# A hybrid RWKV and stick-breaking attention block with convolutional gated FFN

A Trainium2 kernel in Tile, and a series of changes to it. Each change is traced through the code, then its result is given.

The kernel normalises 512 prompt and 32 sample tokens into 16 high and low float32r tile pairs, and `project` multiplies them by split weights into two-bank PSUM tiles. For each of eight head pairs, `rwkv_prep` builds the decayed operands, `rwkv_amat` inverts the chunk matrices, and `rwkv_chain`, coded after the next `rwkv_prep`, runs nine chunks and stores the result in `ocat`. Stick-breaking attention follows with the same one-step skew between `attn_prep` and `attn_main`, and then the output projection and the gated FFN with a three-tap convolution. The scheduler inserts the semaphores from tile accesses. Tiles of one tag share a fixed number of slots and are first written in code order, while other ready work may move ahead.

## The kernel

This version passes the check below.

~~~python
from contextlib import ExitStack
import concourse.bass as bass
import concourse.tile as tile
from concourse import mybir
from concourse._compat import with_exitstack
from concourse.masks import make_identity
F32 = mybir.dt.float32
F32R = mybir.dt.float32r
BF16 = mybir.dt.bfloat16
AF = mybir.ActivationFunctionType
ALU = mybir.AluOpType
PSUM = bass.MemoryType.PSUM
DRAM = bass.MemoryType.DRAM
P = 128
DM = 2048
SEQ = 512
DEC = 32
PAST = 256
T = SEQ + DEC
HT = T // 2
KB = DM // P
DFF = 5632
NFF = DFF // P
NH = 16
NP = 8
HD = 64
C = 64
NC_ = 9
TW = NC_ * C
RMS_EPS = 1e-6
LNX_EPS = 1e-5 * HD
NEG = -1.0e30
KAPPA = 0.6065306597126334
LN2 = 0.6931471805599453
HALVES = [slice(0, HT), slice(HT, T)]
@with_exitstack
def hymba_step(ctx: ExitStack, tc: tile.TileContext, A: dict, O: dict):
    nc = tc.nc
    dma = nc.sync.dma_start
    act = nc.scalar.activation
    V = nc.vector
    G = nc.gpsimd
    uid = [0]
    def nm(s):
        uid[0] += 1
        return f"{s}_{uid[0]}"
    cst = ctx.enter_context(tc.tile_pool(name="cst", bufs=1))
    xp = ctx.enter_context(tc.tile_pool(name="xp", bufs=KB))
    wp = ctx.enter_context(tc.tile_pool(name="wp", bufs=2))
    pj = ctx.enter_context(tc.tile_pool(name="pj", bufs=2, space=PSUM))
    sp_ = ctx.enter_context(tc.tile_pool(name="sps", bufs=2, space=PSUM))
    dr = ctx.enter_context(tc.tile_pool(name="dr", bufs=1, space=DRAM))
    def ps1(tag="pa"):
        return sp_.tile([P, 512], F32, tag=tag, name=nm(tag))
    def mm(tok, out, lhsT, rhs, start, stop):
        i = nc.tensor.matmul(out, lhsT, rhs, start=start, stop=stop, skip_group_check=True)
        tc.stamp_issue_order_token(i.ins, tok)
        return i
    def tr(tok, out, in_, ident):
        i = nc.tensor.transpose(out, in_, ident)
        tc.stamp_issue_order_token(i.ins, tok)
        return i
    SETS = {AF.Exp: "natural_log_exp_and_others", AF.Ln: "natural_log_exp_and_others",
            AF.Tanh: "sigmoid_and_others", AF.Sigmoid: "sigmoid_and_others", AF.Silu: "silu_and_others"}
    tab = {"set": None, "load": None, "since": []}
    def order(later, earlier):
        tc.add_manual_dep(later, earlier.name,
                          mybir.DependencyInfo(mybir.DependencyClass.NoSync, mybir.DependencyReason.SCHED_ONLY),
                          reason="table set")
    def fn(out, in_, func, **kw):
        need = SETS[func]
        if need != tab["set"]:
            ld = nc.scalar.preload_act_table_set(need).ins
            for e in tab["since"]:
                order(ld, e)
            if tab["load"] is not None:
                order(ld, tab["load"])
            tab.update(set=need, load=ld, since=[])
        i = act(out, in_, func, **kw).ins
        order(i, tab["load"])
        tab["since"].append(i)
    ident = cst.tile([P, P], F32, name="ident")
    make_identity(nc, ident)
    blk = cst.tile([P, P], F32, name="blk")
    G.memset(blk, 0.0)
    G.memset(blk[0:64, 0:64], 1.0)
    G.memset(blk[64:128, 64:128], 1.0)
    cen = cst.tile([P, P], F32, name="cen")
    V.scalar_tensor_tensor(cen, blk, -1.0 / HD, ident, op0=ALU.mult, op1=ALU.add)
    ones = cst.tile([P, P], F32, name="ones")
    G.memset(ones, 1.0)
    negtri = cst.tile([P, P], F32R, name="negtri")
    negone = cst.tile([P, P], F32R, name="negone")
    tmp = cst.tile([P, P], F32, name="tmpc")
    G.affine_select(out=tmp, in_=ones, pattern=[[-1, P]], compare_op=ALU.is_ge, fill=0.0, base=0, channel_multiplier=1)
    V.tensor_scalar(negtri, tmp, -1.0, None, op0=ALU.mult)
    V.tensor_scalar(negone, ones, -1.0, None, op0=ALU.mult)
    identb = cst.tile([P, P], BF16, name="identb")
    V.tensor_copy(identb, ident)
    maskb = cst.tile([P, P], BF16, name="maskb")
    V.tensor_scalar(maskb, tmp, NEG, None, op0=ALU.mult)
    cm = cst.tile([P, P], F32, name="cm")
    G.memset(cm, 1.0)
    for h in range(2):
        r = slice(64 * h, 64 * h + 64)
        G.affine_select(out=cm[r, 0:64], in_=cm[r, 0:64], pattern=[[1, 64]], compare_op=ALU.is_gt, fill=0.0,
                        base=0, channel_multiplier=-1)
        G.affine_select(out=cm[r, 64:128], in_=cm[r, 64:128], pattern=[[1, 64]], compare_op=ALU.is_ge, fill=0.0,
                        base=0, channel_multiplier=-1)
    mA = cst.tile([P, 64], F32, name="mA")
    mB = cst.tile([P, 64], F32, name="mB")
    G.memset(mA, 0.0)
    G.memset(mB, 0.0)
    for q in range(4):
        G.memset(mA[32 * q:32 * q + 32, 32 * (q % 2):32 * (q % 2) + 32], 1.0)
    for h in range(2):
        G.memset(mB[64 * h:64 * h + 32, 32:64], 1.0)
    for q in range(4):
        v = mA[32 * q:32 * q + 32, 32 * (q % 2):32 * (q % 2) + 32]
        G.affine_select(out=v, in_=v, pattern=[[1, 32]], compare_op=ALU.is_ge, fill=0.0, base=-16, channel_multiplier=0)
        G.affine_select(out=v, in_=v, pattern=[[0, 32]], compare_op=ALU.is_ge, fill=0.0, base=15, channel_multiplier=-1)
    cbias = cst.tile([P, 4], F32, name="cbias")
    G.memset(cbias[:, 0:1], RMS_EPS)
    G.memset(cbias[:, 1:2], LNX_EPS)
    G.memset(cbias[:, 2:3], 10.0 * LN2)
    eps_b, lnx_b_, l2_b = cbias[:, 0:1], cbias[:, 1:2], cbias[:, 2:3]
    m16 = cst.tile([P, 4], F32, name="m16")
    G.memset(m16, 1.0)
    for h in range(2):
        v = m16[64 * h:64 * h + 64, :]
        G.affine_select(out=v, in_=v, pattern=[[-16, 4]], compare_op=ALU.is_ge, fill=0.0, base=0, channel_multiplier=1)
        G.affine_select(out=v, in_=v, pattern=[[16, 4]], compare_op=ALU.is_ge, fill=0.0, base=15, channel_multiplier=-1)
    par = {}
    def params(rows):
        n = sum(b.shape[0] for _, b in rows)
        nat = cst.tile([P, P], F32, tag="parn", name=nm("parn"))
        off = 0
        dst = cst.tile([P, n], F32, name=nm("par"))
        for name, b in rows:
            dma(nat[off:off + b.shape[0], :], b)
            par[name] = dst[:, off:off + b.shape[0]]
            off += b.shape[0]
        pt = ps1()
        tr(nm("t"), pt[:, :n], nat[:n, :], ident[:n, :n])
        V.tensor_copy(dst, pt[:, :n])
    def r128(ap):
        return ap.rearrange("(n p) -> n p", p=P)
    xh, xl = [], []
    with tc.tile_pool(name="x0", bufs=5) as x0:
        xs_t = []
        tiles = [(A["x_prompt"][0, P * i:P * i + P, :], P) for i in range(4)] + [(A["x_sample"][0], DEC)]
        raws = []
        for src, n in tiles:
            xr = x0.tile([P, DM], F32, tag="xr", name=nm("xr"))
            for q in range(2):
                dma(xr[:n, q * 1024:(q + 1) * 1024], src[:, q * 1024:(q + 1) * 1024])
            raws.append(xr)
        params([("n1", r128(A["norm1_g"][0])), ("mu", r128(A["mu_shift"][0])),
                ("sh", r128(A["state_rwkv_shift"][0, 0, 0])), ("w0", r128(A["w0"][0])), ("a0", r128(A["a0"][0])),
                ("kk", r128(A["k_k"][0])), ("ka", r128(A["k_a"][0])),
                ("rk", A["r_k"][0].rearrange("(p h) d -> p (h d)", h=2))])
        for (src, n), xr in zip(tiles, raws):
            xs = x0.tile([P, DM], F32, tag="xs", name=nm("xs"))
            ss = x0.tile([P, 4], F32, tag="ss", name=nm("ss"))
            act(xs[:n], xr[:n], AF.Square, accum_out=ss[:n, 0:1])
            fn(ss[:n, 1:2], ss[:n, 0:1], AF.Ln, scale=1.0 / DM, bias=eps_b[:n])
            fn(ss[:n, 2:3], ss[:n, 1:2], AF.Exp, scale=-0.5)
            V.tensor_scalar(xs[:n], xr[:n], ss[:n, 2:3], None, op0=ALU.mult)
            xs_t.append((xs, n))
        for kb in range(KB):
            pt = ps1()
            pt2 = ps1("pb")
            tk = nm("t")
            for i, (xs, n) in enumerate(xs_t):
                o = pt[:, P * i:P * i + P] if i < 4 else pt2[:, :n]
                tr(tk, o, xs[:n, kb * P:kb * P + P], ident[:n, :n])
            h = xp.tile([P, T], F32R, tag="xh", name=nm("xh"))
            l = xp.tile([P, T], F32R, tag="xl", name=nm("xl"))
            g = par["n1"][:, kb:kb + 1]
            act(h[:, :SEQ], pt, AF.Copy, scale=g)
            act(h[:, SEQ:], pt2[:, :DEC], AF.Copy, scale=g)
            V.scalar_tensor_tensor(l[:, :SEQ], pt, g, h[:, :SEQ].bitcast(F32), op0=ALU.mult, op1=ALU.subtract)
            V.scalar_tensor_tensor(l[:, SEQ:], pt2[:, :DEC], g, h[:, SEQ:].bitcast(F32), op0=ALU.mult,
                                   op1=ALU.subtract)
            xh.append(h)
            xl.append(l)
    params([("lw", r128(A["lnx_w"][0])), ("lb", r128(A["lnx_b"][0])),
            ("so", A["sb_out_g"][0].rearrange("(p h) d -> p (h d)", h=2)), ("n2", r128(A["norm2_g"][0])),
            ("cb", r128(A["ffn_conv_b"][0])), ("cw0", r128(A["ffn_conv_w"][0, 0]))])
    params([("cw1", r128(A["ffn_conv_w"][0, 1])), ("cw2", r128(A["ffn_conv_w"][0, 2]))])
    params([("cs0", r128(A["state_ffn_conv"][0, 0, 0])), ("cs1", r128(A["state_ffn_conv"][0, 0, 1]))])
    nat = cst.tile([P, P], F32, tag="parn", name=nm("parn"))
    for j, name in enumerate(("q_norm_g", "k_norm_g")):
        for h in range(2):
            dma(nat[j:j + 1, 64 * h:64 * h + 64], A[name])
    pt = ps1()
    tr(nm("t"), pt[:, :2], nat[:2, :], ident[:2, :2])
    qkg = cst.tile([P, 2], F32, name="qkg")
    V.tensor_scalar(qkg[:, 0:1], pt[:, 0:1], 0.125, None, op0=ALU.mult)
    V.tensor_copy(qkg[:, 1:2], pt[:, 1:2])
    oka = cst.tile([P, NP], F32, name="oka")
    V.tensor_scalar(oka, par["ka"], -1.0, 1.0, op0=ALU.mult, op1=ALU.add)
    WN = 4
    def load_w(w, row0, n, c0):
        with tc.high_priority():
            raw = wp.tile([P, n, P], F32, tag="wr", name=nm("wr"), bufs=4, padded_shape=[P, WN, P])
            hi = wp.tile([P, n, P], F32R, tag="wh", name=nm("wh"), bufs=3, padded_shape=[P, WN, P])
            lo = wp.tile([P, n, P], F32R, tag="wl", name=nm("wl"), bufs=3, padded_shape=[P, WN, P])
            dma(raw, w[row0:row0 + n * P, c0:c0 + P].rearrange("(k p) n -> p k n", p=P))
            nc.scalar.copy(hi, raw)
            V.tensor_tensor(lo, raw, hi.bitcast(F32), op=ALU.subtract)
        return hi, lo
    def project(w, c0, row0, nk, rh, rl):
        ps = pj.tile([P, 2, 512], F32, tag="pj", name=nm("pj"))
        tok = nm("pj")
        k = 0
        while k < nk:
            n = min(WN, nk - k)
            hi, lo = load_w(w, row0 + k * P, n, c0)
            for q in range(n):
                kk = k + q
                for t, s in enumerate(HALVES):
                    mm(tok, ps[:, t, :HT], hi[:, q, :], rh[kk][:, s], kk == 0, False)
                    mm(tok, ps[:, t, :HT], hi[:, q, :], rl[kk][:, s], False, False)
                for t, s in enumerate(HALVES):
                    mm(tok, ps[:, t, :HT], lo[:, q, :], rh[kk][:, s], False, kk == nk - 1)
            k += n
        return ps
    w_in = A["w_in"][0]
    side = tc.tile_pool(name="side", bufs=1)
    pool = side.__enter__()
    BUFS = {"t": 10, "e": 2, "m": 6, "y": 4, "b": 4}
    def tt(dtype=F32, w=TW, tag="t"):
        return pool.tile([P, w], dtype, tag=tag, name=nm(tag), bufs=BUFS[tag], padded_shape=[P, TW])
    def sm(shape, tag, bufs=2, dtype=F32):
        return pool.tile(shape, dtype, tag=tag, name=nm(tag), bufs=bufs)
    shout = cst.tile([P, 2, 26], F32, name="shout")
    om = cst.tile([P, 26], F32, name="om")
    V.tensor_scalar(om, par["mu"], -1.0, 1.0, op0=ALU.mult, op1=ALU.add)
    def shift_mix(ps, b, dst=None):
        x = tt(tag="e")
        if dst is None:
            dst = tt()
        with tc.high_priority():
            G.memset(x[:, 0:1], 0.0)
            G.tensor_copy(x[:, SEQ + 1:SEQ + 2], par["sh"][:, b:b + 1])
            V.tensor_copy(x[:, 1:1 + HT], ps[:, 0, :HT])
            V.tensor_copy(x[:, 1 + HT:1 + SEQ], ps[:, 1, :SEQ - HT])
            V.tensor_copy(x[:, SEQ + 2:T + 2], ps[:, 1, SEQ - HT:HT])
            act(dst[:, :T].rearrange("p (u t) -> p u t", u=2), ps[:, :, :HT], AF.Copy, scale=om[:, b:b + 1])
        G.tensor_copy(shout[:, 0, b:b + 1], x[:, SEQ:SEQ + 1])
        G.tensor_copy(shout[:, 1, b:b + 1], x[:, T + 1:T + 2])
        m = par["mu"][:, b:b + 1]
        V.scalar_tensor_tensor(dst[:, :SEQ], x[:, :SEQ], m, dst[:, :SEQ], op0=ALU.mult, op1=ALU.add)
        V.scalar_tensor_tensor(dst[:, SEQ:T], x[:, SEQ + 1:T + 1], m, dst[:, SEQ:T], op0=ALU.mult, op1=ALU.add)
        return dst
    def headsum(src, lhsT=None, n=T):
        lhsT = blk if lhsT is None else lhsT
        out = []
        h0 = (n // 2) if n > 512 else n
        for a in range(0, n, h0):
            p = ps1()
            mm(nm("hs"), p[:, :h0], lhsT, src[:, a:a + h0], True, True)
            out.append((p, slice(a, a + h0), h0))
        return out
    dpad = pool.tile([P, 16, 32], F32, name="dpad")
    G.memset(dpad, 0.0)
    smask = pool.tile([P, NC_, C], F32, name="smask")
    G.memset(smask, 1.0)
    G.memset(smask[:, :, 0:1], 0.0)
    lin = pool.tile([P, T], F32, name="lin")
    gin = pool.tile([P, T], F32, name="gin")
    ps = project(w_in, 48 * P + 0, 0, KB, xh, xl)
    x = shift_mix(ps, 24)
    fn(lin[0:64, :], x[0:64, :T], AF.Tanh)
    V.tensor_copy(lin[64:128, :], x[64:128, :T])
    ps = project(w_in, 49 * P, 0, KB, xh, xl)
    x = shift_mix(ps, 25)
    fn(gin, x[:, :T], AF.Sigmoid)
    ocat = dr.tile([16, P, T], F32, name="ocat", bufs=1)
    def sigmoid(ps_list, bias):
        e = tt()
        m = tt()
        for p, s, n in ps_list:
            act(e[:, s], p[:, :n], AF.Abs, bias=bias)
            V.tensor_scalar(m[:, s], p[:, :n], bias, 0.0, op0=ALU.add, op1=ALU.min)
        fn(e[:, :T], e[:, :T], AF.Exp, scale=-1.0)
        fn(e[:, :T], e[:, :T], AF.Ln, bias=1.0)
        G.tensor_tensor(m[:, :T], m[:, :T], e[:, :T], op=ALU.subtract)
        out = tt()
        G.memset(out[:, T:], 0.0)
        fn(out[:, :T], m[:, :T], AF.Exp)
        return out
    def c3(ap, w=C):
        return ap.rearrange("p (c t) -> p c t", t=w)
    CH = [(0, 5), (5, 9)]
    def rwkv_prep(p):
        S = {}
        lw2 = sm([P, P], "lw2")
        dma(lw2[0:64, :], A["w2"][0, :, p * P:p * P + P])
        dma(lw2[64:128, :], A["a2"][0, :, p * P:p * P + P])
        lora = []
        for r in (slice(0, 64), slice(64, 128)):
            o = []
            for a in HALVES:
                q = ps1()
                mm(nm("lo"), q[:, :HT], lw2[r, :], lin[r, a], True, True)
                o.append((q, a, HT))
            lora.append(sigmoid(o, (par["w0"] if r.start == 0 else par["a0"])[:, p:p + 1]))
        sig, a = lora
        cum = tt()
        V.tensor_tensor_scan(cum, smask.rearrange("p c t -> p (c t)"), sig, 0.0, ALU.mult, ALU.add)
        G.tensor_tensor(sig, cum, sig, op=ALU.subtract)
        eexc, einc, eneg = tt(), tt(), tt()
        fn(eexc, sig, AF.Exp, scale=-KAPPA)
        fn(einc, cum, AF.Exp, scale=-KAPPA)
        fn(eneg, cum, AF.Exp, scale=KAPPA)
        xr = shift_mix(project(w_in, (24 + p) * P, 0, KB, xh, xl), p)
        G.memset(xr[:, T:], 0.0)
        AR = sm([P, NC_, 2, C], "AR", 1)
        V.tensor_tensor(AR[:, :, 1, :], c3(xr), c3(einc), op=ALU.mult)
        xk = shift_mix(project(w_in, (32 + p) * P, 0, KB, xh, xl), 8 + p)
        G.memset(xk[:, T:], 0.0)
        sq = tt()
        act(sq, xk, AF.Square, scale=par["kk"][:, p:p + 1])
        rn = tt()
        for q, s, n in headsum(sq):
            V.tensor_scalar(rn[:, s], q[:, :n], 1e-24, None, op0=ALU.max)
        fn(rn[:, :T], rn[:, :T], AF.Ln, scale=float(2 ** 20))
        fn(rn[:, :T], rn[:, :T], AF.Exp, scale=-0.5, bias=l2_b)
        kkn = tt()
        V.scalar_tensor_tensor(kkn[:, :T], xk[:, :T], par["kk"][:, p:p + 1], rn[:, :T], op0=ALU.mult, op1=ALU.mult)
        G.memset(kkn[:, T:], 0.0)
        V.scalar_tensor_tensor(AR[:, :, 0, :], c3(kkn), -1.0, c3(eexc), op0=ALU.mult, op1=ALU.mult)
        kp = tt()
        V.tensor_scalar(kp, a, par["ka"][:, p:p + 1], oka[:, p:p + 1], op0=ALU.mult, op1=ALU.add)
        G.tensor_tensor(kp, kp, xk, op=ALU.mult)
        G.tensor_tensor(a, a, kkn, op=ALU.mult)
        TIL = sm([P, NC_, 2, C], "TH", 1)
        for h in range(2):
            r = slice(64 * h, 64 * h + 64)
            V.tensor_tensor(TIL[r, :, h, :], c3(a[r]), c3(eneg[r]), op=ALU.mult)
            V.tensor_tensor(TIL[r, :, 1 - h, :], c3(kp[r]), c3(eneg[r]), op=ALU.mult)
        pc = sm([P, NC_, 1], "pc")
        G.tensor_copy(pc, c3(einc)[:, :, C - 1:C])
        V.scalar_tensor_tensor(kp[:, :T], xr[:, :T], par["rk"][:, p:p + 1], kp[:, :T], op0=ALU.mult, op1=ALU.mult)
        vx = sm([P, C + TW], "vx", 1)
        xv = vx[:, C:]
        shift_mix(project(w_in, (40 + p) * P, 0, KB, xh, xl), 16 + p, dst=xv)
        G.memset(xv[:, T:], 0.0)
        G.memset(vx[:, 0:C], 0.0)
        bon = tt(tag="b")
        for q, s, n in headsum(kp):
            V.tensor_tensor(bon[:, s], q[:, :n], xv[:, s], op=ALU.mult)
        S.update(AR=AR, TIL=TIL, vx=vx, bon=bon, pc=pc)
        return S
    def rwkv_amat(p, S):
        AR, TIL, vx = S["AR"], S["TIL"], S["vx"]
        AM = [sm([P, NC_, P], f"AM{h}", 1) for h in range(2)]
        N = tt(tag="m")
        N3 = c3(N)
        for h in range(2):
            r = slice(64 * h, 64 * h + 64)
            for c0 in range(0, NC_, 4):
                n = min(4, NC_ - c0)
                q = ps1("pb")
                tk = nm("am")
                for c in range(n):
                    mm(tk, q[:, c * P:c * P + P], TIL[r, c0 + c].rearrange("p u t -> p (u t)"),
                       AR[r, c0 + c].rearrange("p u t -> p (u t)"), True, True)
                V.tensor_tensor(AM[h][:, c0:c0 + n, :], c3(q, P)[:, :n, :],
                                cm[:, None, :].to_broadcast([P, n, P]), op=ALU.mult)
            V.tensor_copy(N3[r], AM[h][r, :, 0:C])
            nc.scalar.copy(AM[h][r, :, 0:C], AR[r, :, 0, :])
        HAT = TIL.rearrange("p c u t -> p c (u t)")
        V.tensor_tensor(HAT, HAT, S["pc"].to_broadcast([P, NC_, P]), op=ALU.mult)
        D3 = dpad.rearrange("p k c -> p c k")[:, 0:NC_, :]
        V.tensor_scalar(D3, N3[:, :, 0:16], m16[:, 0:1], None, op0=ALU.mult)
        for i in range(1, 4):
            V.scalar_tensor_tensor(D3, N3[:, :, 16 * i:16 * i + 16], m16[:, i:i + 1], D3, op0=ALU.mult, op1=ALU.add)
        E = tt(w=512, tag="m").rearrange("p (a b c) -> p a b c", a=16, b=2)
        flat = lambda x: x.rearrange("p a b c -> p (a b c)")
        V.transpose(out=flat(E), in_=dpad.rearrange("p k c -> p (k c)"))
        X = tt(w=512, tag="m").rearrange("p (a b c) -> p a b c", a=16, b=2)
        G.memset(X, 0.0)
        G.affine_select(out=X, in_=X, pattern=[[1, 16], [0, 2], [-1, 16]], compare_op=ALU.not_equal, fill=1.0, base=0,
                        channel_multiplier=0)
        t2 = tt(w=512, tag="m").rearrange("p (a b c) -> p a b c", a=16, b=2)
        for j in range(15, 0, -1):
            w = 16 - j
            V.tensor_tensor(t2[:, 0:w, :, 0:j], E[:, j:j + 1, :, 0:j].to_broadcast([P, w, 2, j]),
                            X[:, j:16, :, j:j + 1].to_broadcast([P, w, 2, j]), op=ALU.mult)
            V.tensor_tensor(X[:, j:16, :, 0:j], X[:, j:16, :, 0:j], t2[:, 0:w, :, 0:j], op=ALU.add)
        XT = tt(w=512, tag="m").rearrange("p (a b c) -> p a b c", a=16, b=2)
        G.tensor_copy(XT.rearrange("p r i k -> p k i r"), X)
        M, MT = tt(tag="m"), tt(tag="m")
        for src, dst in ((X, M), (XT, MT)):
            Z = tt(w=512, tag="m").rearrange("p (k c) -> p k c", k=16)
            V.transpose(out=Z.rearrange("p k c -> p (k c)"), in_=flat(src))
            for i in range(4):
                G.tensor_scalar(c3(dst)[:, :, 16 * i:16 * i + 16], Z.rearrange("p k c -> p c k")[:, 0:NC_, :],
                                m16[:, i:i + 1], None, op0=ALU.mult)
        NA, NB = tt(tag="m"), tt(tag="m")
        G.tensor_tensor(c3(NA), N3, mA[:, None, :].to_broadcast([P, NC_, C]), op=ALU.mult)
        G.tensor_tensor(c3(NB), N3, mB[:, None, :].to_broadcast([P, NC_, C]), op=ALU.mult)
        def prod(L, R, fin):
            for a, b in CH:
                q = ps1("pb")
                tk = nm("iv")
                for c in range(a, b):
                    for h in range(2):
                        r = slice(64 * h, 64 * h + 64)
                        mm(tk, q[r, (c - a) * C:(c - a + 1) * C], c3(L)[r, c, :], c3(R)[r, c, :], True, True)
                fin(q[:, :(b - a) * C], slice(a * C, b * C))
        GA = tt(tag="m")
        prod(NA, MT, lambda q, s: nc.scalar.copy(GA[:, s], q))
        M2, M2T = tt(tag="m"), tt(tag="m")
        prod(GA, M, lambda q, s: V.tensor_tensor(M2[:, s], q, M[:, s], op=ALU.add))
        prod(M, GA, lambda q, s: V.tensor_tensor(M2T[:, s], q, MT[:, s], op=ALU.add))
        GB = tt(tag="m")
        prod(NB, M2T, lambda q, s: nc.scalar.copy(GB[:, s], q))
        MI = tt(tag="b")
        prod(GB, M2, lambda q, s: V.tensor_tensor(MI[:, s], q, M2[:, s], op=ALU.add))
        BK = sm([P, NC_, P], "BK", 1)
        for c0 in range(0, NC_, 4):
            n = min(4, NC_ - c0)
            q = ps1("pb")
            tk = nm("bk")
            for c in range(n):
                tr(tk, q[:, c * P:c * P + P], HAT[:, c0 + c, :], ident)
            nc.scalar.copy(BK[:, c0:c0 + n, :], c3(q, P)[:, :n, :])
        XV = [sm([P, NC_, 2, C], f"XV{h}", 1) for h in range(2)]
        for w0_ in range(0, 10, 4):
            n = min(4, 10 - w0_)
            q = ps1("pb")
            tk = nm("vt")
            for w in range(n):
                ww = w0_ + w
                if ww < 9:
                    tr(tk, q[:, w * P:w * P + P], vx[:, ww * C:ww * C + 2 * C], ident)
                else:
                    tr(tk, q[0:64, w * P:w * P + P], vx[:, ww * C:ww * C + C], ident)
            q3 = c3(q, P)
            m = min(n, NC_ - w0_)
            if m > 0:
                for u in range(2):
                    nc.scalar.copy(XV[0][64:128, w0_:w0_ + m, u, :], q3[64:128, 0:m, 0:64])
            a = max(w0_, 1)
            for u in range(2):
                V.tensor_copy(XV[1][0:64, a - 1:w0_ + n - 1, u, :], q3[0:64, a - w0_:n, 64:128])
        S.update(AM=AM, MI=MI, BK=BK, XV=XV)
    def rwkv_chain(p, S):
        AR, AM, MI, BK, XV, pc = S["AR"], S["AM"], S["MI"], S["BK"], S["XV"], S["pc"]
        R = [slice(0, 64), slice(64, 128)]
        q = ps1("pb")
        st_in = sm([64, 2, HD], "stin")
        dma(st_in, A["state_rwkv"][0, 0, 2 * p:2 * p + 2].rearrange("h v k -> v h k"))
        tr(nm("st"), q[:, :64], st_in.rearrange("v h k -> v (h k)"), ident[0:64, 0:64])
        for h in range(2):
            G.memset(XV[h][R[h], 0, 0, :], 0.0)
            nc.scalar.copy(XV[h][R[h], 8, 0, :], q[R[h], :64])
        stout = sm([P, 2, C], "stout", 2)
        for c in range(NC_):
            q = ps1("pb")
            tk = nm("ru")
            for h in range(2):
                mm(tk, q[R[h], 0:C], AM[h][:, c, 0:C], XV[h][:, c, 0, :], True, True)
            ru = sm([P, C], "ru")
            V.tensor_copy(ru, q[:, 0:C])
            q2 = ps1("pb")
            tk = nm("uu")
            for h in range(2):
                mm(tk, q2[R[h], 0:C], c3(MI)[R[h], c, :], ru[R[h], :], True, True)
            nc.scalar.copy(XV[0][R[0], c, 1, :], q2[R[0], 0:C])
            V.tensor_copy(XV[1][R[1], c, 1, :], q2[R[1], 0:C])
            q3 = ps1("pb")
            tk = nm("xx")
            for h in range(2):
                mm(tk, q3[R[h], 0:C], BK[:, c, 64 * h:64 * h + 64], XV[h][:, c, 1, :], True, True)
            for h in range(2):
                dst = XV[h][R[h], c + 1, 0, :] if c < 7 else stout[R[h], c - 7, :]
                V.scalar_tensor_tensor(dst, XV[h][R[h], c, 0, :], pc[R[h], c, :], q3[R[h], 0:C], op0=ALU.mult,
                                       op1=ALU.add)
        q = ps1("pb")
        tk = nm("so")
        so = sm([64, 2, P], "so")
        for u in range(2):
            tr(tk, q[0:64, u * P:u * P + P], stout[:, u, :], ident)
        V.tensor_copy(so.rearrange("v u k -> v (u k)"), q[0:64, 0:2 * P])
        dma(O["rwkv_prompt"][0, 0, 2 * p:2 * p + 2].rearrange("h v k -> v h k"), so[:, 0, :].rearrange("v (h k) -> v h k", h=2))
        dma(O["rwkv_sample"][0, 0, 2 * p:2 * p + 2].rearrange("h v k -> v h k"), so[:, 1, :].rearrange("v (h k) -> v h k", h=2))
        y = tt(tag="y")
        for a, b in CH:
            q = ps1("pb")
            tk = nm("y")
            for c in range(a, b):
                for h in range(2):
                    o = q[R[h], (c - a) * C:(c - a + 1) * C]
                    mm(tk, o, XV[h][R[h], c, 0, :], AR[R[h], c, 1, :], True, False)
                    mm(tk, o, XV[h][:, c, 1, :], AM[h][:, c, C:2 * C], False, True)
            nc.scalar.copy(y[:, a * C:b * C], q[:, :(b - a) * C])
        sq, yc, rs = tt(tag="y"), tt(tag="y"), tt(tag="y")
        for q, s, n in headsum(y, cen):
            act(sq[:, s], q[:, :n], AF.Square)
            V.tensor_copy(yc[:, s], q[:, :n])
        for q, s, n in headsum(sq):
            fn(rs[:, s], q[:, :n], AF.Ln, scale=1.0 / HD, bias=lnx_b_)
        fn(rs[:, :T], rs[:, :T], AF.Exp, scale=-0.5)
        V.scalar_tensor_tensor(yc[:, :T], yc[:, :T], par["lw"][:, p:p + 1], rs[:, :T], op0=ALU.mult, op1=ALU.mult)
        V.scalar_tensor_tensor(yc[:, :T], yc[:, :T], par["lb"][:, p:p + 1], S["bon"][:, :T], op0=ALU.add, op1=ALU.add)
        g2 = sm([P, P], "g2")
        dma(g2, A["g2"][0, :, p * P:p * P + P])
        for q, s, n in headsum(gin, g2):
            V.tensor_tensor(yc[:, s], q[:, :n], yc[:, s], op=ALU.mult)
        dma(ocat[8 + p], yc[:, :T])
    SIDE = 4000
    prev = None
    for p in range(NP):
        S = rwkv_prep(p)
        with tc.high_priority(SIDE):
            if prev is not None:
                rwkv_chain(*prev)
            rwkv_amat(p, S)
        prev = (p, S)
    with tc.high_priority(SIDE):
        rwkv_chain(*prev)
    cv = [sm([P, NH, HD], f"AM{b}", 1) for b in range(2)]
    zs = sm([P, 2, NH * DEC], "XV0", 1)
    vn = sm([DEC, NH, HD], "XV1", 1)
    zn = tt(tag="b")
    for b in range(2):
        dma(cv[b], A["cache_sb_v"][0, 0, :, b * P:b * P + P, :].rearrange("h t d -> t h d"))
    def attn_prep(p):
        out = {}
        for j, b in (("q", 0), ("k", 8)):
            ps = project(w_in, (b + p) * P, 0, KB, xh, xl)
            x = tt(tag="e")
            sq = tt()
            with tc.high_priority():
                for t, s in enumerate(HALVES):
                    nc.scalar.copy(x[:, s], ps[:, t, :HT])
                    act(sq[:, s], ps[:, t, :HT], AF.Square)
            rn = tt()
            for q, s, n in headsum(sq):
                fn(rn[:, s], q[:, :n], AF.Ln, scale=1.0 / HD, bias=eps_b)
            fn(rn[:, :T], rn[:, :T], AF.Exp, scale=-0.5)
            g = qkg[:, 0:1] if j == "q" else qkg[:, 1:2]
            y = tt()
            V.scalar_tensor_tensor(y[:, :T], x[:, :T], g, rn[:, :T], op0=ALU.mult, op1=ALU.mult)
            out[j] = y
        ps = project(w_in, (16 + p) * P, 0, KB, xh, xl)
        v = tt(tag="e")
        with tc.high_priority():
            for t, s in enumerate(HALVES):
                nc.scalar.copy(v[:, s], ps[:, t, :HT])
        for j, src in (("k", out["k"]), ("v", v)):
            tm = sm([P, 5, P], "TH" if j == "k" else ("AR", "BK")[p % 2], 1)
            q = ps1()
            q2 = ps1()
            tk = nm("kt")
            for i in range(4):
                tr(tk, q[:, i * P:i * P + P], src[:, i * P:i * P + P], ident)
            tr(tk, q2[0:DEC, 0:P], src[:, SEQ:T], ident)
            nc.scalar.copy(tm[:, 0:4, :], c3(q, P))
            V.tensor_copy(tm[0:DEC, 4, :], q2[0:DEC, 0:P])
            hs = slice(2 * p, 2 * p + 2)
            for h in range(2):
                dma(O[f"{j}_prompt"][0, 0, 2 * p + h].rearrange("(c t) d -> t c d", t=P),
                    tm[:, 0:4, 64 * h:64 * h + 64])
            dma(O[f"{j}_sample"][0, 0, hs].rearrange("h t d -> t h d"),
                tm[0:DEC, 4, :].rearrange("t (h d) -> t h d", h=2))
            if j == "v":
                G.tensor_copy(vn[:, hs, :], tm[0:DEC, 4, :].rearrange("t (h d) -> t h d", h=2))
            out[j + "t"] = tm
        ck = sm([P, 2, 2, HD], "ck")
        for b in range(2):
            dma(ck[:, b], A["cache_sb_k"][0, 0, 2 * p:2 * p + 2, b * P:b * P + P, :].rearrange("h t d -> t h d"))
        q = ps1()
        tk = nm("ck")
        for b in range(2):
            tr(tk, q[:, b * P:b * P + P], ck[:, b].rearrange("t h d -> t (h d)"), ident)
        kc = tt()
        nc.scalar.copy(kc[:, 0:2 * P], q[:, 0:2 * P])
        for h in range(2):
            r = slice(64 * h, 64 * h + 64)
            q = ps1()
            tk = nm("zs")
            for b in range(2):
                mm(tk, q[:, b * DEC:(b + 1) * DEC], kc[r, b * P:b * P + P], out["q"][r, SEQ:T], True, True)
            mm(tk, q[0:DEC, 2 * DEC:3 * DEC], out["k"][r, SEQ:T], out["q"][r, SEQ:T], True, True)
            s = slice((2 * p + h) * DEC, (2 * p + h + 1) * DEC)
            V.tensor_copy(zs[:, :, s], c3(q, DEC)[:, 0:2, :])
            V.tensor_copy(zn[0:DEC, s], q[0:DEC, 2 * DEC:3 * DEC])
        return out
    def softplus_split(z, n, pr=P):
        e = tt(w=n)
        act(e[:pr], z, AF.Abs)
        fn(e[:pr], e[:pr], AF.Exp, scale=-1.0)
        fn(e[:pr], e[:pr], AF.Ln, bias=1.0)
        V.scalar_tensor_tensor(e[:pr], z, 0.0, e[:pr], op0=ALU.max, op1=ALU.add)
        h = tt(F32R, n, "m")
        l = tt(F32R, n, "m")
        G.tensor_copy(h[:pr], e[:pr])
        G.tensor_tensor(l[:pr], e[:pr], h[:pr].bitcast(F32), op=ALU.subtract)
        return h, l
    GRP = [(3, 2), (1,), (0,)]
    ZW = [512, 384, 256, 128]
    ZPOS = {3: (0, 0), 2: (0, 128), 1: (1, 0), 0: (2, 0)}
    ZN = [384, 384, 512]
    def out_norm(o, n, g, dst):
        sq = tt(w=n)
        act(sq, o, AF.Square)
        rn = tt(w=n)
        for q, s, m in headsum(sq, n=n):
            fn(rn[:, s], q[:, :m], AF.Ln, scale=1.0 / HD, bias=eps_b)
        fn(rn, rn, AF.Exp, scale=-0.5)
        V.scalar_tensor_tensor(dst, o, g, rn, op0=ALU.mult, op1=ALU.mult)
    def attn_main(p, D):
        vt = D["vt"]
        ob = ps1()
        for h in range(2):
            r = slice(64 * h, 64 * h + 64)
            sp = []
            tkv = nm("pv")
            for k, bs in enumerate(GRP):
                zb = ps1("pb")
                tk = nm("z")
                for b in bs:
                    o = ZPOS[b][1]
                    mm(tk, zb[:, o:o + ZW[b]], D["k"][r, b * P:b * P + P], D["q"][r, b * P:SEQ], b == bs[0], False)
                    mm(tk, zb[:, o:o + P], identb, maskb, False, False)
                sp.append(softplus_split(zb[:, :ZN[k]], ZN[k]))
                for b in bs:
                    o = ZPOS[b][1]
                    for b2 in range(3, b - 1, -1):
                        k2, o2 = ZPOS[b2]
                        w = ZW[b2]
                        L = negtri if b2 == b else negone
                        for part in sp[k2]:
                            mm(tk, zb[:, o + ZW[b] - w:o + ZW[b]], L, part[:, o2:o2 + w], False, False)
                a = tt(w=ZN[k], tag="y")
                fn(a, zb[:, :ZN[k]], AF.Exp)
                for b in bs:
                    o = ZPOS[b][1]
                    mm(tkv, ob[r, b * P:SEQ], vt[:, b, 64 * h:64 * h + 64], a[:, o:o + ZW[b]], b == 3, b == 0)
        oo = tt(w=SEQ, tag="b")
        nc.scalar.copy(oo, ob)
        out_norm(oo, SEQ, par["so"][:, p:p + 1], oo)
        dma(ocat[p, :, 0:SEQ], oo)
    prev = None
    for p in range(NP):
        D = attn_prep(p)
        if prev is not None:
            with tc.high_priority(SIDE):
                attn_main(*prev)
        prev = (p, D)
    attn_main(*prev)
    W = NH * DEC
    zn3 = zn[0:DEC, :W].rearrange("j (h i) -> j h i", i=DEC)
    G.affine_select(out=zn3, in_=zn3, pattern=[[0, NH], [1, DEC]], compare_op=ALU.is_gt, fill=NEG, base=0,
                    channel_multiplier=-1)
    spl = [softplus_split(zs[:, b, :], W) for b in range(2)] + [softplus_split(zn[0:DEC, :W], W, DEC)]
    at = []
    for b in range(3):
        q = ps1()
        tk = nm("zz")
        first = True
        for b2 in range(2, b - 1, -1):
            L = negtri if b2 == b else negone
            kr = P if b2 < 2 else DEC
            for part in spl[b2]:
                mm(tk, q[:, :W], L[0:kr, :], part[0:kr, :W], first, False)
                first = False
        a = tt(w=W, tag="y")
        if b < 2:
            V.tensor_tensor(a, q[:, :W], zs[:, b, :], op=ALU.add)
            fn(a, a, AF.Exp)
        else:
            V.tensor_tensor(a[0:DEC], q[0:DEC, :W], zn[0:DEC, :W], op=ALU.add)
            fn(a[0:DEC], a[0:DEC], AF.Exp)
        at.append(a)
    q = ps1()
    for h in range(NH):
        r = slice(64 * (h % 2), 64 * (h % 2) + 64)
        tk = nm("pv")
        o = q[r, (h // 2) * DEC:(h // 2 + 1) * DEC]
        s = slice(h * DEC, (h + 1) * DEC)
        for b in range(2):
            mm("pvs", o, cv[b][:, h, :], at[b][:, s], b == 0, False)
        mm("pvs", o, vn[:, h, :], at[2][0:DEC, s], False, True)
    os_ = tt(w=NP * DEC)
    nc.scalar.copy(os_, q[:, :NP * DEC])
    sq = tt(w=NP * DEC)
    act(sq, os_, AF.Square)
    rn = tt(w=NP * DEC)
    for q, s, m in headsum(sq, n=NP * DEC):
        fn(rn, q[:, :m], AF.Ln, scale=1.0 / HD, bias=eps_b)
    fn(rn, rn, AF.Exp, scale=-0.5)
    V.tensor_tensor(os_, os_, rn, op=ALU.mult)
    os3 = c3(os_, DEC)
    V.tensor_tensor(os3, os3, par["so"][:, :, None].to_broadcast([P, NP, DEC]), op=ALU.mult)
    dma(ocat[0:NP, :, SEQ:T].rearrange("n p t -> p n t"), os3)
    q = ps1()
    tr(nm("sh"), q[0:52, 0:P], shout.rearrange("p u b -> p (u b)"), ident)
    sho = sm([52, P], "sho", 1)
    V.tensor_copy(sho, q[0:52, 0:P])
    dma(r128(O["shift_prompt"][0, 0, 0]), sho[0:26, :])
    dma(r128(O["shift_sample"][0, 0, 0]), sho[26:52, :])
    side.__exit__(None, None, None)
    fp = ctx.enter_context(tc.tile_pool(name="ffn", bufs=1, reuse_waits="tile"))
    def ft(w=548, dtype=F32, tag="f", bufs=6):
        return fp.tile([P, w], dtype, tag=tag, name=nm(tag), bufs=bufs)
    oh, ol = [], []
    for kb in range(KB):
        raw = ft(T)
        dma(raw[:, :T], ocat[kb])
        h = xp.tile([P, T], F32R, tag="xh", name=nm("oh"))
        l = xp.tile([P, T], F32R, tag="xl", name=nm("ol"))
        nc.scalar.copy(h, raw[:, :T])
        V.tensor_tensor(l, raw[:, :T], h.bitcast(F32), op=ALU.subtract)
        oh.append(h)
        ol.append(l)
    x1 = fp.tile([P, KB, T], F32, name="x1")
    sacc = fp.tile([P, T], F32, name="sacc")
    rs2 = fp.tile([P, T], F32, name="rs2")
    gh, gl = [], []
    for m in range(KB):
        ms = slice(m * P, m * P + P)
        xr = fp.tile([P, 5, P], F32, tag="xr2", name=nm("xr2"), bufs=2)
        dma(xr[:, 0:4, :], A["x_prompt"][0, :, ms].rearrange("(i t) f -> t i f", t=P))
        dma(xr[0:DEC, 4, :], A["x_sample"][0, :, ms])
        q, q2 = ps1(), ps1()
        tk = nm("xt")
        for i in range(4):
            tr(tk, q[:, i * P:i * P + P], xr[:, i, :], ident)
        tr(tk, q2[:, 0:DEC], xr[0:DEC, 4, :], ident[0:DEC, 0:DEC])
        nc.scalar.copy(x1[:, m, 0:SEQ], q)
        nc.scalar.copy(x1[:, m, SEQ:T], q2[:, 0:DEC])
        ps = project(A["w_out"][0], m * P, 0, KB, oh, ol)
        with tc.high_priority():
            x3 = x1[:, m, :].rearrange("p (u t) -> p u t", u=2)
            V.tensor_tensor(x3, ps[:, :, :HT], x3, op=ALU.add)
        sq = ft(T)
        act(sq[:, :T], x1[:, m, :], AF.Square)
        if m == 0:
            G.tensor_copy(sacc, sq[:, :T])
        else:
            G.tensor_tensor(sacc, sacc, sq[:, :T], op=ALU.add)
        h = xp.tile([P, T], F32R, tag="xh", name=nm("gh"))
        l = xp.tile([P, T], F32R, tag="xl", name=nm("gl"))
        g = par["n2"][:, m:m + 1]
        act(h, x1[:, m, :], AF.Copy, scale=g)
        V.scalar_tensor_tensor(l, x1[:, m, :], g, h.bitcast(F32), op0=ALU.mult, op1=ALU.subtract)
        gh.append(h)
        gl.append(l)
    for t, s in enumerate(HALVES):
        q = ps1()
        mm(nm("n2"), q[:, :HT], ones, sacc[:, s], True, True)
        fn(rs2[:, s], q[:, :HT], AF.Ln, scale=1.0 / DM, bias=eps_b)
    fn(rs2, rs2, AF.Exp, scale=-0.5)
    cvout = fp.tile([P, 2, 2, NFF], F32, name="cvout")
    SEG = [(0, 0, HT, 0), (1, 0, SEQ - HT, HT), (1, SEQ - HT, HT, SEQ)]
    def ffn_block(f):
        pg = project(A["w_ffn_gate"][0], f * P, 0, KB, gh, gl)
        g = ft()
        with tc.high_priority():
            G.memset(g[:, 0:2], 0.0)
            G.tensor_copy(g[:, 514:515], par["cs0"][:, f:f + 1])
            G.tensor_copy(g[:, 515:516], par["cs1"][:, f:f + 1])
            for u, a, b, t in SEG:
                o = t + 2 if t < SEQ else t + 4
                V.tensor_tensor(g[:, o:o + b - a], pg[:, u, a:b], rs2[:, t:t + b - a], op=ALU.mult)
        G.tensor_copy(cvout[:, 0, :, f], g[:, 512:514])
        G.tensor_copy(cvout[:, 1, :, f], g[:, 546:548])
        c = ft()
        n = 546
        V.tensor_scalar(c[:, :n], g[:, 0:n], par["cw0"][:, f:f + 1], par["cb"][:, f:f + 1], op0=ALU.mult, op1=ALU.add)
        V.scalar_tensor_tensor(c[:, :n], g[:, 1:1 + n], par["cw1"][:, f:f + 1], c[:, :n], op0=ALU.mult, op1=ALU.add)
        V.scalar_tensor_tensor(c[:, :n], g[:, 2:2 + n], par["cw2"][:, f:f + 1], c[:, :n], op0=ALU.mult, op1=ALU.add)
        s = ft()
        fn(s[:, :n], c[:, :n], AF.Silu)
        G.tensor_tensor(s[:, :SEQ], s[:, :SEQ], rs2[:, :SEQ], op=ALU.mult)
        G.tensor_tensor(s[:, SEQ:T], s[:, SEQ + 2:T + 2], rs2[:, SEQ:T], op=ALU.mult)
        pu = project(A["w_ffn_up"][0], f * P, 0, KB, gh, gl)
        hh = ft(T)
        with tc.high_priority():
            h3 = hh[:, :T].rearrange("p (u t) -> p u t", u=2)
            V.tensor_tensor(h3, pu[:, :, :HT], s[:, :T].rearrange("p (u t) -> p u t", u=2), op=ALU.mult)
        h = fp.tile([P, T], F32R, tag="hh", name=nm("hh"), bufs=9)
        l = fp.tile([P, T], F32R, tag="hl", name=nm("hl"), bufs=9)
        nc.scalar.copy(h, hh[:, :T])
        V.tensor_tensor(l, hh[:, :T], h.bitcast(F32), op=ALU.subtract)
        return h, l
    f = 0
    for n in (8, 8, 7, 7, 7, 7):
        hs = [ffn_block(f + i) for i in range(n)]
        for m in range(KB):
            ps = project(A["w_ffn_down"][0], m * P, f * P, n, [a for a, _ in hs], [b for _, b in hs])
            with tc.high_priority():
                x3 = x1[:, m, :].rearrange("p (u t) -> p u t", u=2)
                V.tensor_tensor(x3, ps[:, :, :HT], x3, op=ALU.add)
            if f + n == NFF and m % 4 == 3:
                fs = slice((m - 3) * P, (m + 1) * P)
                for i in range(5):
                    rows = P if i < 4 else DEC
                    q = ps1()
                    tk = nm("yt")
                    for j in range(4):
                        tr(tk, q[0:rows, j * P:j * P + P], x1[:, m - 3 + j, i * P:i * P + rows], ident)
                    yo = ft()
                    if i % 2:
                        nc.scalar.copy(yo[0:rows, 0:512], q[0:rows, :])
                    else:
                        V.tensor_copy(yo[0:rows, 0:512], q[0:rows, :])
                    dst = O["y_prompt"][0, i * P:i * P + P, fs] if i < 4 else O["y_sample"][0, :, fs]
                    dma(dst, yo[0:rows, 0:512])
        f += n
    for u, name in enumerate(("conv_prompt", "conv_sample")):
        q = ps1()
        tr(nm("cv"), q[0:88, 0:P], cvout[:, u].rearrange("p w f -> p (w f)"), ident)
        co = fp.tile([88, P], F32, tag="co", name=nm("co"), bufs=2)
        V.tensor_copy(co, q[0:88, 0:P])
        for w in range(2):
            dma(r128(O[name][0, 0, w]), co[44 * w:44 * w + 44, :])
_INS = ["x_prompt", "x_sample", "cache_sb_k", "cache_sb_v", "state_rwkv", "state_rwkv_shift", "state_ffn_conv",
        "norm1_g", "w_in", "q_norm_g", "k_norm_g", "sb_out_g", "mu_shift", "w0", "w2", "a0", "a2", "g2", "k_k", "k_a",
        "r_k", "lnx_w", "lnx_b", "w_out", "norm2_g", "w_ffn_up", "w_ffn_gate", "ffn_conv_w", "ffn_conv_b",
        "w_ffn_down"]
_OUTS = [("y_prompt", (1, 512, 2048)), ("y_sample", (1, 32, 2048)),
         ("k_prompt", (1, 1, 16, 512, 64)), ("v_prompt", (1, 1, 16, 512, 64)), ("rwkv_prompt", (1, 1, 16, 64, 64)),
         ("shift_prompt", (1, 1, 1, 3328)), ("conv_prompt", (1, 1, 2, 5632)),
         ("k_sample", (1, 1, 16, 32, 64)), ("v_sample", (1, 1, 16, 32, 64)), ("rwkv_sample", (1, 1, 16, 64, 64)),
         ("shift_sample", (1, 1, 1, 3328)), ("conv_sample", (1, 1, 2, 5632))]
def kernel(**inputs):
    import numpy as _np
    import concourse.bacc as _bacc
    import concourse.tile as _tile
    from concourse import mybir as _mybir
    from concourse.bass_utils import run_bass_kernel_spmd as _run
    nc = _bacc.Bacc("TRN2", target_bir_lowering=False, num_devices=1)
    arrays, args, outs = {}, {}, {}
    for name in _INS:
        a = _np.ascontiguousarray(inputs[name])
        arrays[f"in_{name}"] = a
        args[name] = nc.dram_tensor(f"in_{name}", a.shape, _mybir.dt.from_np(a.dtype), kind="ExternalInput").ap()
    for name, shape in _OUTS:
        outs[name] = nc.dram_tensor(f"out_{name}", shape, _mybir.dt.float32, kind="ExternalOutput").ap()
    with _tile.TileContext(nc) as tc:
        hymba_step(tc, args, outs)
    r = _run(nc, [arrays], core_ids=[0])
    return tuple(r.results[0][f"out_{name}"] for name, _ in _OUTS)
~~~

## The check

Each version is built for the chip and then run in the instruction-level simulator with its race detector on. The run must end, and the outputs must be finite and agree with the reference within bounds. A version can fail by a data race (a PSUM bank conflict among them), a semaphore race, a deadlock, NaN or inf, wrong values, a read of memory that it has not written, or a refusal by the build. The simulator fills memory that was never written with NaN and refuses most reads of bytes that still belong to an earlier tile. Tile gives a tile its slot at its first write; tiles of one tag take their slots in the order in which the code first writes them, while other ready work may be reordered; a deadlock over slots is found when the kernel is built.

## Change 1, to the kernel above

~~~diff
--- before.py
+++ after.py
@@ -200,12 +200,11 @@
     V.tensor_copy(qkg[:, 1:2], pt[:, 1:2])
     oka = cst.tile([P, NP], F32, name="oka")
     V.tensor_scalar(oka, par["ka"], -1.0, 1.0, op0=ALU.mult, op1=ALU.add)
-    WN = 4
     def load_w(w, row0, n, c0):
         with tc.high_priority():
-            raw = wp.tile([P, n, P], F32, tag="wr", name=nm("wr"), bufs=4, padded_shape=[P, WN, P])
-            hi = wp.tile([P, n, P], F32R, tag="wh", name=nm("wh"), bufs=3, padded_shape=[P, WN, P])
-            lo = wp.tile([P, n, P], F32R, tag="wl", name=nm("wl"), bufs=3, padded_shape=[P, WN, P])
+            raw = wp.tile([P, n, P], F32, tag="wr", name=nm("wr"), bufs=3, padded_shape=[P, 8, P])
+            hi = wp.tile([P, n, P], F32R, tag="wh", name=nm("wh"), padded_shape=[P, 8, P])
+            lo = wp.tile([P, n, P], F32R, tag="wl", name=nm("wl"), padded_shape=[P, 8, P])
             dma(raw, w[row0:row0 + n * P, c0:c0 + P].rearrange("(k p) n -> p k n", p=P))
             nc.scalar.copy(hi, raw)
             V.tensor_tensor(lo, raw, hi.bitcast(F32), op=ALU.subtract)
@@ -215,7 +214,7 @@
         tok = nm("pj")
         k = 0
         while k < nk:
-            n = min(WN, nk - k)
+            n = min(8, nk - k)
             hi, lo = load_w(w, row0 + k * P, n, c0)
             for q in range(n):
                 kk = k + q
@@ -229,7 +228,7 @@
     w_in = A["w_in"][0]
     side = tc.tile_pool(name="side", bufs=1)
     pool = side.__enter__()
-    BUFS = {"t": 10, "e": 2, "m": 6, "y": 4, "b": 4}
+    BUFS = {"t": 11, "e": 3, "m": 7, "y": 4, "b": 4}
     def tt(dtype=F32, w=TW, tag="t"):
         return pool.tile([P, w], dtype, tag=tag, name=nm(tag), bufs=BUFS[tag], padded_shape=[P, TW])
     def sm(shape, tag, bufs=2, dtype=F32):
@@ -336,13 +335,15 @@
         V.tensor_scalar(kp, a, par["ka"][:, p:p + 1], oka[:, p:p + 1], op0=ALU.mult, op1=ALU.add)
         G.tensor_tensor(kp, kp, xk, op=ALU.mult)
         G.tensor_tensor(a, a, kkn, op=ALU.mult)
-        TIL = sm([P, NC_, 2, C], "TH", 1)
+        TIL = sm([P, NC_, 2, C], "TH")
         for h in range(2):
             r = slice(64 * h, 64 * h + 64)
             V.tensor_tensor(TIL[r, :, h, :], c3(a[r]), c3(eneg[r]), op=ALU.mult)
             V.tensor_tensor(TIL[r, :, 1 - h, :], c3(kp[r]), c3(eneg[r]), op=ALU.mult)
+        HAT = sm([P, NC_, P], "TH")
         pc = sm([P, NC_, 1], "pc")
         G.tensor_copy(pc, c3(einc)[:, :, C - 1:C])
+        V.tensor_tensor(HAT, TIL.rearrange("p c u t -> p c (u t)"), pc.to_broadcast([P, NC_, P]), op=ALU.mult)
         V.scalar_tensor_tensor(kp[:, :T], xr[:, :T], par["rk"][:, p:p + 1], kp[:, :T], op0=ALU.mult, op1=ALU.mult)
         vx = sm([P, C + TW], "vx", 1)
         xv = vx[:, C:]
@@ -352,10 +353,10 @@
         bon = tt(tag="b")
         for q, s, n in headsum(kp):
             V.tensor_tensor(bon[:, s], q[:, :n], xv[:, s], op=ALU.mult)
-        S.update(AR=AR, TIL=TIL, vx=vx, bon=bon, pc=pc)
+        S.update(AR=AR, TIL=TIL, HAT=HAT, vx=vx, bon=bon, pc=pc)
         return S
     def rwkv_amat(p, S):
-        AR, TIL, vx = S["AR"], S["TIL"], S["vx"]
+        AR, TIL, HAT, vx = S["AR"], S["TIL"], S["HAT"], S["vx"]
         AM = [sm([P, NC_, P], f"AM{h}", 1) for h in range(2)]
         N = tt(tag="m")
         N3 = c3(N)
@@ -372,8 +373,6 @@
                                 cm[:, None, :].to_broadcast([P, n, P]), op=ALU.mult)
             V.tensor_copy(N3[r], AM[h][r, :, 0:C])
             nc.scalar.copy(AM[h][r, :, 0:C], AR[r, :, 0, :])
-        HAT = TIL.rearrange("p c u t -> p c (u t)")
-        V.tensor_tensor(HAT, HAT, S["pc"].to_broadcast([P, NC_, P]), op=ALU.mult)
         D3 = dpad.rearrange("p k c -> p c k")[:, 0:NC_, :]
         V.tensor_scalar(D3, N3[:, :, 0:16], m16[:, 0:1], None, op0=ALU.mult)
         for i in range(1, 4):
@@ -554,7 +553,7 @@
             for t, s in enumerate(HALVES):
                 nc.scalar.copy(v[:, s], ps[:, t, :HT])
         for j, src in (("k", out["k"]), ("v", v)):
-            tm = sm([P, 5, P], "TH" if j == "k" else ("AR", "BK")[p % 2], 1)
+            tm = sm([P, 5, P], "TH")
             q = ps1()
             q2 = ps1()
             tk = nm("kt")
~~~

The change doubles the weight chunk to eight blocks, resizes the `wp` and `BUFS` counts, and computes `HAT` in `rwkv_prep` as a separate tile, with two "TH" buffers. Two things are to be checked: whether all SBUF pools open together with `side` fit in a partition, and whether `TIL`, `HAT` and later `tm` can pass through the two "TH" slots without a circular wait.

A tile of `tt` takes 576 floats, 2304 bytes; `BUFS` now sums to 29, giving 66816 bytes. "TH" takes two of 4608, 9216 bytes. "AR", "BK", "AM0", "AM1", "XV0" and "XV1" take 27648; `dpad`, `smask`, `lin` and `gin` take 8704; "lw2", "pc", "vx", "stin", "stout", "ru", "so", "g2", "ck" and "sho" take 11904, with each "pc" padded from 36 to 64 bytes. `side` therefore asks for 124288 bytes per partition.

Still open are `xp`, two tags of 16 tiles of 2176 bytes, 69632, and `wp`, seven chunks of 8 x 128 floats, 28672. The three come to 222592 bytes. The Trainium skill's SBUF page leaves about 208 KiB, 212992 bytes, beside the DMA-descriptor scratch, so `side` lacks 9600 bytes before `cst` is counted.

The two "TH" slots close no circle: `rwkv_amat(p)` holds the last readers of `TIL` and `HAT` and precedes `rwkv_prep(p + 1)`; in attention the k `tm` is released by its stores while the v `tm` waits for `attn_main`. The build stops when `side` is placed.

Verdict: the build refuses it.

Result: the version was refused by the build.

~~~text
ValueError: Not enough space for pool "side" with 121.375 kb per partition, max_allocated=0 in MemoryType.SB. There was 104.25 kb per partition left
  Pool allocated at kernel.py:230
  line 848, in kernel: hymba_step(tc, args, outs)
~~~

## Change 2, to the kernel above

~~~diff
--- before.py
+++ after.py
@@ -378,29 +378,29 @@
         V.tensor_scalar(D3, N3[:, :, 0:16], m16[:, 0:1], None, op0=ALU.mult)
         for i in range(1, 4):
             V.scalar_tensor_tensor(D3, N3[:, :, 16 * i:16 * i + 16], m16[:, i:i + 1], D3, op0=ALU.mult, op1=ALU.add)
-        E = tt(w=512, tag="m").rearrange("p (a b c) -> p a b c", a=16, b=2)
+        E = tt(w=512).rearrange("p (a b c) -> p a b c", a=16, b=2)
         flat = lambda x: x.rearrange("p a b c -> p (a b c)")
         V.transpose(out=flat(E), in_=dpad.rearrange("p k c -> p (k c)"))
-        X = tt(w=512, tag="m").rearrange("p (a b c) -> p a b c", a=16, b=2)
+        X = tt(w=512).rearrange("p (a b c) -> p a b c", a=16, b=2)
         G.memset(X, 0.0)
         G.affine_select(out=X, in_=X, pattern=[[1, 16], [0, 2], [-1, 16]], compare_op=ALU.not_equal, fill=1.0, base=0,
                         channel_multiplier=0)
-        t2 = tt(w=512, tag="m").rearrange("p (a b c) -> p a b c", a=16, b=2)
+        t2 = tt(w=512).rearrange("p (a b c) -> p a b c", a=16, b=2)
         for j in range(15, 0, -1):
             w = 16 - j
             V.tensor_tensor(t2[:, 0:w, :, 0:j], E[:, j:j + 1, :, 0:j].to_broadcast([P, w, 2, j]),
                             X[:, j:16, :, j:j + 1].to_broadcast([P, w, 2, j]), op=ALU.mult)
             V.tensor_tensor(X[:, j:16, :, 0:j], X[:, j:16, :, 0:j], t2[:, 0:w, :, 0:j], op=ALU.add)
-        XT = tt(w=512, tag="m").rearrange("p (a b c) -> p a b c", a=16, b=2)
+        XT = tt(w=512).rearrange("p (a b c) -> p a b c", a=16, b=2)
         G.tensor_copy(XT.rearrange("p r i k -> p k i r"), X)
-        M, MT = tt(tag="m"), tt(tag="m")
+        M, MT = tt(), tt()
         for src, dst in ((X, M), (XT, MT)):
-            Z = tt(w=512, tag="m").rearrange("p (k c) -> p k c", k=16)
+            Z = tt(w=512).rearrange("p (k c) -> p k c", k=16)
             V.transpose(out=Z.rearrange("p k c -> p (k c)"), in_=flat(src))
             for i in range(4):
                 G.tensor_scalar(c3(dst)[:, :, 16 * i:16 * i + 16], Z.rearrange("p k c -> p c k")[:, 0:NC_, :],
                                 m16[:, i:i + 1], None, op0=ALU.mult)
-        NA, NB = tt(tag="m"), tt(tag="m")
+        NA, NB = tt(), tt()
         G.tensor_tensor(c3(NA), N3, mA[:, None, :].to_broadcast([P, NC_, C]), op=ALU.mult)
         G.tensor_tensor(c3(NB), N3, mB[:, None, :].to_broadcast([P, NC_, C]), op=ALU.mult)
         def prod(L, R, fin):
~~~

The change moves `E`, `X`, `t2`, `XT`, `M`, `MT`, `Z`, `NA` and `NB` in `rwkv_amat` from tag "m" to tag "t". Two things are to be checked: whether the ten "t" slots cover these tiles beside those `rwkv_prep` still holds, and whether `M`, `MT`, `NA` and `NB` reach their last `prod` reads without waiting on a later "t" tile.

`rwkv_prep(p)` first writes sixteen "t" tiles, from `e` of the first `sigmoid` to `kp`. `AR` has one slot, which comes back after the `y` matmuls of `rwkv_chain(p - 1)`, so `eexc`, `einc`, `xr` and `kkn` can stay held for it. With `a`, `eneg`, `xk` and `kp` that is eight of ten. The chain takes no "t" slot and its `y` matmuls use "pb", so `AR` does come free. Every "t" tile of `rwkv_prep` has its last reader inside `rwkv_prep`. `rwkv_amat` then writes `E`, `X`, `t2`, `XT`, `M`, `MT`, two `Z`, `NA` and `NB`: ten tiles for ten slots, even with none released between.

The last reads of `NA`, `M`, `MT` and `NB` are the first four `prod` calls and their adds. These write `GA`, `M2`, `M2T` and `GB`, which with `N` take five of six "m" slots. Each "pb" tile is emptied by its `fin`. The next "t" request is `e` in `rwkv_prep(p + 1)`; it can wait for a slot that these reads free, and none of them waits for it.

Verdict: it passes the check.

Result: the version passed the check.

## Change 3, to the kernel above

~~~diff
--- before.py
+++ after.py
@@ -405,26 +405,26 @@
         G.tensor_tensor(c3(NB), N3, mB[:, None, :].to_broadcast([P, NC_, C]), op=ALU.mult)
         def prod(L, R, fin):
             for a, b in CH:
-                q = ps1("pb")
+                q = ps1()
                 tk = nm("iv")
                 for c in range(a, b):
                     for h in range(2):
                         r = slice(64 * h, 64 * h + 64)
                         mm(tk, q[r, (c - a) * C:(c - a + 1) * C], c3(L)[r, c, :], c3(R)[r, c, :], True, True)
                 fin(q[:, :(b - a) * C], slice(a * C, b * C))
-        GA = tt(tag="m")
+        GA = tt()
         prod(NA, MT, lambda q, s: nc.scalar.copy(GA[:, s], q))
-        M2, M2T = tt(tag="m"), tt(tag="m")
+        M2, M2T = tt(), tt()
         prod(GA, M, lambda q, s: V.tensor_tensor(M2[:, s], q, M[:, s], op=ALU.add))
         prod(M, GA, lambda q, s: V.tensor_tensor(M2T[:, s], q, MT[:, s], op=ALU.add))
-        GB = tt(tag="m")
+        GB = tt()
         prod(NB, M2T, lambda q, s: nc.scalar.copy(GB[:, s], q))
-        MI = tt(tag="b")
+        MI = tt()
         prod(GB, M2, lambda q, s: V.tensor_tensor(MI[:, s], q, M2[:, s], op=ALU.add))
         BK = sm([P, NC_, P], "BK", 1)
         for c0 in range(0, NC_, 4):
             n = min(4, NC_ - c0)
-            q = ps1("pb")
+            q = ps1()
             tk = nm("bk")
             for c in range(n):
                 tr(tk, q[:, c * P:c * P + P], HAT[:, c0 + c, :], ident)
@@ -432,7 +432,7 @@
         XV = [sm([P, NC_, 2, C], f"XV{h}", 1) for h in range(2)]
         for w0_ in range(0, 10, 4):
             n = min(4, 10 - w0_)
-            q = ps1("pb")
+            q = ps1()
             tk = nm("vt")
             for w in range(n):
                 ww = w0_ + w
~~~

The change moves `GA`, `M2`, `M2T`, `GB` and `MI` to tag "t", and the `prod`, `BK` and `XV` PSUM tiles to "pa". Two things are to be checked: whether the next `rwkv_prep` can run in the "t" slots left while `MI` waits for `rwkv_chain`, and whether the "pa" tiles of `rwkv_prep`, `rwkv_chain` and `rwkv_amat` can take two slots in code order.

`GA`, `M2`, `M2T` and `GB` have their last readers among the `prod` calls of the same `rwkv_amat(p)`. `MI` is read by `c3(MI)[R[h], c, :]` in `rwkv_chain(p)`, coded after `rwkv_prep(p + 1)`, so that call has nine "t" slots. Its largest set is eight, at `kp`: `a`, `eexc`, `einc`, `eneg`, `xr`, `xk`, `kkn` and `kp`, with `AR` still unwritten. Up to its `y` matmuls the chain takes no "t" or "pa" slot, so it releases `MI` and the `AR` slot without any tile of `rwkv_prep(p + 1)`.

The "pa" order is eight tiles of `rwkv_prep(p)` (four for `lora`, two per `headsum`), six `headsum` tiles of `rwkv_chain(p - 1)`, then ten `prod`, three `BK` and three `XV` tiles of `rwkv_amat(p)`. No more than two are filled before a reader empties them. The first eight feed `e`, `m`, `rn` and `bon`, none of which needs `AR`. The later readers write `sq`, `yc`, `rs`, the "t" results, `BK` and `XV`, whose slots are returned by earlier code. Two slots therefore serve the whole order.

Verdict: it passes the check.

Result: the version passed the check.

## Change 4, to the kernel above

~~~diff
--- before.py
+++ after.py
@@ -452,7 +452,7 @@
     def rwkv_chain(p, S):
         AR, AM, MI, BK, XV, pc = S["AR"], S["AM"], S["MI"], S["BK"], S["XV"], S["pc"]
         R = [slice(0, 64), slice(64, 128)]
-        q = ps1("pb")
+        q = ps1()
         st_in = sm([64, 2, HD], "stin")
         dma(st_in, A["state_rwkv"][0, 0, 2 * p:2 * p + 2].rearrange("h v k -> v h k"))
         tr(nm("st"), q[:, :64], st_in.rearrange("v h k -> v (h k)"), ident[0:64, 0:64])
@@ -461,19 +461,19 @@
             nc.scalar.copy(XV[h][R[h], 8, 0, :], q[R[h], :64])
         stout = sm([P, 2, C], "stout", 2)
         for c in range(NC_):
-            q = ps1("pb")
+            q = ps1()
             tk = nm("ru")
             for h in range(2):
                 mm(tk, q[R[h], 0:C], AM[h][:, c, 0:C], XV[h][:, c, 0, :], True, True)
             ru = sm([P, C], "ru")
             V.tensor_copy(ru, q[:, 0:C])
-            q2 = ps1("pb")
+            q2 = ps1()
             tk = nm("uu")
             for h in range(2):
                 mm(tk, q2[R[h], 0:C], c3(MI)[R[h], c, :], ru[R[h], :], True, True)
             nc.scalar.copy(XV[0][R[0], c, 1, :], q2[R[0], 0:C])
             V.tensor_copy(XV[1][R[1], c, 1, :], q2[R[1], 0:C])
-            q3 = ps1("pb")
+            q3 = ps1()
             tk = nm("xx")
             for h in range(2):
                 mm(tk, q3[R[h], 0:C], BK[:, c, 64 * h:64 * h + 64], XV[h][:, c, 1, :], True, True)
~~~

The change moves the initial-state tile and the per-chunk `q`, `q2` and `q3` of `rwkv_chain` from PSUM tag "pb" to "pa". Two things are to be checked: whether the next `rwkv_prep`'s earlier "pa" tiles can all be released without the `AR` slot that `rwkv_chain` still holds, and whether two "pa" slots carry `q`, `q2` and `q3` through each chunk.

`AR` has one slot. Its write in `rwkv_prep(p)` waits for the `y` matmuls of `rwkv_chain(p - 1)`, which need every chunk's "pa" tiles. Those queue behind eight of `rwkv_prep(p)`: four for `lora`, two for `headsum(sq)`, two for `headsum(kp)`. Their readers fill `e`, `m`, `rn` and `bon`. `kp` is made from `a`, `xk` and `xr`, not from `AR`. `TIL` and `vx` take slots that `rwkv_amat(p - 1)` released, and `bon` is third of four "b" slots beside the earlier `bon` and `MI`. With `eexc`, `einc`, `xr` and `kkn` kept for `AR`, at most eight of ten "t" slots are held. All eight "pa" tiles are released without `AR`.

The initial tile is emptied by the copies into `XV[h][R[h], 8, 0, :]`. In a chunk, `V.tensor_copy(ru, q[:, 0:C])` empties `q`; two copies empty `q2` into the `XV` columns that `q3`'s matmuls read; `V.scalar_tensor_tensor`, run once for each head, empties `q3`. So `q3` takes the slot of `q`, and the next `q` that of `q2`. Two slots carry nine chunks, and the `y` matmuls then free `AR`.

Verdict: it passes the check.

Result: the version passed the check.

## Change 5, to the kernel above

~~~diff
--- before.py
+++ after.py
@@ -481,7 +481,7 @@
                 dst = XV[h][R[h], c + 1, 0, :] if c < 7 else stout[R[h], c - 7, :]
                 V.scalar_tensor_tensor(dst, XV[h][R[h], c, 0, :], pc[R[h], c, :], q3[R[h], 0:C], op0=ALU.mult,
                                        op1=ALU.add)
-        q = ps1("pb")
+        q = ps1()
         tk = nm("so")
         so = sm([64, 2, P], "so")
         for u in range(2):
@@ -489,9 +489,9 @@
         V.tensor_copy(so.rearrange("v u k -> v (u k)"), q[0:64, 0:2 * P])
         dma(O["rwkv_prompt"][0, 0, 2 * p:2 * p + 2].rearrange("h v k -> v h k"), so[:, 0, :].rearrange("v (h k) -> v h k", h=2))
         dma(O["rwkv_sample"][0, 0, 2 * p:2 * p + 2].rearrange("h v k -> v h k"), so[:, 1, :].rearrange("v (h k) -> v h k", h=2))
-        y = tt(tag="y")
+        y = tt()
         for a, b in CH:
-            q = ps1("pb")
+            q = ps1()
             tk = nm("y")
             for c in range(a, b):
                 for h in range(2):
@@ -499,7 +499,7 @@
                     mm(tk, o, XV[h][R[h], c, 0, :], AR[R[h], c, 1, :], True, False)
                     mm(tk, o, XV[h][:, c, 1, :], AM[h][:, c, C:2 * C], False, True)
             nc.scalar.copy(y[:, a * C:b * C], q[:, :(b - a) * C])
-        sq, yc, rs = tt(tag="y"), tt(tag="y"), tt(tag="y")
+        sq, yc, rs = tt(), tt(), tt()
         for q, s, n in headsum(y, cen):
             act(sq[:, s], q[:, :n], AF.Square)
             V.tensor_copy(yc[:, s], q[:, :n])
@@ -527,7 +527,7 @@
     cv = [sm([P, NH, HD], f"AM{b}", 1) for b in range(2)]
     zs = sm([P, 2, NH * DEC], "XV0", 1)
     vn = sm([DEC, NH, HD], "XV1", 1)
-    zn = tt(tag="b")
+    zn = tt()
     for b in range(2):
         dma(cv[b], A["cache_sb_v"][0, 0, :, b * P:b * P + P, :].rearrange("h t d -> t h d"))
     def attn_prep(p):
~~~

The change moves `y`, `sq`, `yc`, `rs` and `zn` to tag "t", and the state-output and `y` PSUM tiles of `rwkv_chain` to "pa". Two things are to be checked: whether `y` can get "t" and "pa" slots while the next `rwkv_prep` waits for `AR`, and whether attention's "t" tiles fit in the slots left while `zn` stays live.

In `rwkv_chain(p - 1)` the state-output `q` and the two `y` tiles queue on "pa" behind eight tiles of `rwkv_prep(p)`, whose readers write `e`, `m`, `rn` and `bon` and never need `AR`. `V.tensor_copy(so.rearrange("v u k -> v (u k)"), q[0:64, 0:2 * P])` empties the first, and the two `CH` halves take two slots. The tile `y` follows `kp` in "t". With `AR` unwritten, `a`, `eexc`, `einc`, `eneg`, `xr`, `xk`, `kkn` and `kp` are eight, so `y` is the ninth of ten. The `y` matmuls, the last readers of the old `AR`, can therefore run; the new `AR` is written, its inputs go, and `sq`, `yc` and `rs` follow.

`zn` takes its slot at its first copy in `attn_prep(0)`, after `kc`, and leaves nine. In `attn_prep(p + 1)` the q and k tiles of `p` and the new q tile stay, joined by `sq`, `rn` and the new k tile: six, seven with `zn`. In `attn_main(p)` four q and k tiles, `zn` and one `e` make six, and each `e` is released by the split into `h` and `l`; the `sq` and `rn` of `out_norm` make seven.

Verdict: it passes the check.

Result: the version passed the check.
